# A change to a kernel

A Trainium2 kernel in Tile. Each change is traced through the code before it is run; then its result is given, and at the end why.

## The inputs

From the reference program:

~~~python
D_MODEL = 1024
BATCH = 1
SEQ = 512
DEPTH = 2
HEAD_DIM = 64
GRID_W = 64
Q_BLOCK = 128
EPS = 1e-6
NEG_BIG = -1e30
F_MIN = 1e-6
A_HEADS = 6
A_KV_HEADS = 2
ROPE_THETA = 10000.0
B_HEADS = 4
B_KEY_DIM = 64
B_CHUNK = 64
C_HEADS = 6
C_KV_HEADS = 2
C_BRANCHES = ((128, 1), (512, 4), (2048, 16))
D_FF = 2816
CONV_W = 3
A_W = A_HEADS * HEAD_DIM
B_W = B_HEADS * HEAD_DIM
B_K = B_HEADS * B_KEY_DIM
C_W = C_HEADS * HEAD_DIM
MIX_W = A_W + B_W + C_W
SPLITS = (A_W, A_KV_HEADS * HEAD_DIM, A_KV_HEADS * HEAD_DIM,
          B_K, B_K, B_K, B_W, B_W,
          C_W, C_KV_HEADS * HEAD_DIM, C_KV_HEADS * HEAD_DIM)
IN_W = sum(SPLITS)
DEPTH_2 = 1
CTX_LEN = 256
A_CHUNK = 2 * GRID_W
A_WIDTH = D_MODEL
A_GROUPS = 8
A_GROUP_DIM = A_WIDTH // A_GROUPS
GLA_HEADS = 4
GLA_DK = D_MODEL // 2
GLA_DV = D_MODEL
GLA_HEAD_K = GLA_DK // GLA_HEADS
GLA_HEAD_V = GLA_DV // GLA_HEADS
GLA_GATE_RANK = 16
GLA_TAU = 16.0
GLA_CHUNK = 64
N_EXPERTS = 16
N_EXPERT_GROUPS = 4
TOP_K = 2
def setup_inputs(seed=0):
    out = dict(first_inputs(seed))
    for name, value in second_inputs(seed + 1).items():
        if name != "x":
            out[name + "_2"] = value
    return out
def setup_inputs(seed=0):
    import zlib
    import numpy as np
    out = dict(_drawn_inputs(seed))
    spreads = {}
    factors = {'norm_g': 3.765,
     'a_q_norm': 8.0,
     'a_k_norm': 8.0,
     'b_out_norm': 5.973,
     'c_q_norm': 8.0,
     'c_k_norm': 8.0,
     'conv_b': 3.76,
     'ctx_2': 6.189,
     'c_ctx_2': 8.0,
     'b_mod_2': 3.534,
     'g_norm1_2': 8.0,
     'g_norm2_2': 38.08,
     'b_gate2_2': 6.697,
     'gla_norm_g_2': 184.089,
     'sgu_ln_g_2': 64.0,
     'sgu_ln_b_2': 143.262,
     'sgu_b_2': 64.0,
     'b_branch_2': 29.939,
     'b_router_2': 49.217,
     'g_final_2': 179.898}
    for name, (base, spread) in spreads.items():
        noise = np.random.default_rng([zlib.crc32(name.encode()), seed]).standard_normal(out[name].shape)
        drawn = base * np.exp(spread * noise) if base else spread * noise
        out[name] = __import__('jax').numpy.asarray(drawn.astype(out[name].dtype))
    for name, factor in factors.items():
        out[name] = (out[name] * factor).astype(out[name].dtype)
    return out
~~~

## The kernel

This version passes the check below. Parts that the changes do not touch are left out, as marked.

~~~python
import math
from contextlib import ExitStack, contextmanager, nullcontext
from itertools import chain
import numpy as np
import concourse.bass as bass
import concourse.tile as tile
from concourse import mybir
F32 = mybir.dt.float32
F32R = mybir.dt.float32r
I32 = mybir.dt.int32
BF16 = mybir.dt.bfloat16
AF = mybir.ActivationFunctionType
ALU = mybir.AluOpType
AX = mybir.AxisListType
PSUM = bass.MemoryType.PSUM
DRAM = bass.MemoryType.DRAM
P = 128
D = 1024
S = 512
KD = D // P
NT = S // P
# ... lines 22 to 27 left out
NCT = CTX // P
E = 16
DE = 1536
IN2 = 7200
EXTRA = 7
BLOCKS = E + EXTRA + 1
# ... lines 34 to 36 left out
def host_constants():
    out = {}
    out["c_ident"] = np.eye(P, dtype=np.float32)
    n_rows = S // 64
    row = np.repeat(np.arange(n_rows), 64).astype(np.float32)
    col = np.tile(np.arange(64), n_rows).astype(np.float32)
    inv = (np.float32(10000.0) ** (-np.arange(0, 32, 2, dtype=np.float32) / np.float32(32.0))).astype(np.float32)
    ar = (row[:, None] * inv).astype(np.float32)
    ac = (col[:, None] * inv).astype(np.float32)
    cos = np.concatenate([np.cos(ar), np.cos(ar), np.cos(ac), np.cos(ac)], axis=1)
    sin = np.concatenate([-np.sin(ar), np.sin(ar), -np.sin(ac), np.sin(ac)], axis=1)
    rope = np.stack([cos, sin], axis=1).astype(np.float32)
    out["c_rope"] = np.ascontiguousarray(rope.reshape(NT, P, 2, 64).transpose(1, 0, 2, 3))
    d = np.arange(P)[:, None] - (np.arange(896) - 384)[None, :]
    ad = np.abs(d)
    mult = ((ad <= 64).astype(np.float64) + ((ad <= 256) & (ad % 4 == 0)) + ((ad <= 1024) & (ad % 16 == 0)))
    slopes = (2.0 ** (-8.0 * np.arange(1, 7) / 6)).astype(np.float32)
    tab = np.where(mult[None] > 0, np.log(np.maximum(mult[None], 1.0)) - slopes[:, None, None].astype(np.float64) * ad[None],
                   NEG_BIG).astype(np.float32)
    out["c_bias"] = np.ascontiguousarray(tab)
    s = np.arange(P)[:, None]
    t = np.arange(P)[None, :]
    masks = []
    for h in LEVELS[1:]:
        masks.append((s // (2 * h) == t // (2 * h)) & (s // h != t // h))
    same8 = s // 8 == t // 8
    masks.append(same8 & (s <= t))
    masks.append(same8 & (s >= t))
    same64 = s // 64 == t // 64
    masks.append(same64 & (s <= t))
    masks.append(same64 & (s >= t))
    masks.append(s < t)
    out["c_mask"] = np.ascontiguousarray(np.stack(masks, axis=1).astype(np.float32))
    reset = np.ones((P, S), np.float32)
    reset[:, ::64] = 0.0
# ... lines 72 to 78 stand in the diff
    blk[64:, 1] = 1.0
    out["c_blk"] = blk
    return out
def rows(ap, n):
    return bass.AP(tensor=ap.tensor, offset=ap.offset, ap=[[P, n], [1, P]])
def bcast_rows(ap, n):
    return bass.AP(tensor=ap.tensor, offset=ap.offset, ap=[[0, P], [1, n]])
def alternate(*parts):
    parts = list(parts)
    while parts:
        parts = [p for p in parts if next(p, parts) is not parts]
class Split:
    def __init__(self, hi, lo):
        self.hi, self.lo = hi, lo
    def __getitem__(self, k):
        return Split(self.hi[k], self.lo[k])
class Kernel:
    def __init__(self, ctx, tc, aps):
        self.ctx, self.tc, self.nc, self.i = ctx, tc, tc.nc, aps
        pool = lambda name, bufs=1, **k: ctx.enter_context(tc.tile_pool(name=name, bufs=bufs, **k))
        self.main = pool("main")
        self.sm = pool("sm", 2)
        self.n = 0
        self.keep = pool("keep")
        self.table = self.hold = None
        self.hold_parts = []
        self.psum = None
        self.open_psum(("ps", 8))
# ... lines 107 to 113 stand in the diff
    def weight_pool(self, pool, un, bufs, parts=None):
        self.w, self.wp, self.un, self.wb = pool, parts or pool, un, bufs
    def raw(self):
        return self.w.tile([P, self.un], F32, tag="raw", bufs=self.wb[0], name=self.nm("raw"))
    def tmp(self):
        return self.sm.tile([P, S], F32, tag="t2", bufs=4, name=self.nm("t2"))
    def bank(self, tag="ps"):
        return self.psum.tile([P, 512], F32, tag=tag, bufs=self.banks[tag], name=self.nm(tag))
# ... lines 122 to 128 left out
    def open_work(self):
# ... lines 130 to 132 left out
        self.weight_pool(pool("w"), 1024, (4, 3))
    def close_work(self):
        self.work.close()
    def split(self, dst, src):
        self.nc.scalar.activation(dst.hi, src, AF.Copy)
        self.nc.vector.tensor_tensor(dst.lo, src, dst.hi.bitcast(F32), op=ALU.subtract)
    def mm3(self, out, l, r, start, stop):
        mm = self.nc.tensor.matmul
        mm(out, l.hi, r.hi, start=start, stop=False)
        mm(out, l.hi, r.lo, start=False, stop=False)
        mm(out, l.lo, r.hi, start=False, stop=stop)
    def unit(self, srcs, k, n):
        raw = self.raw()
        hi = self.wp.tile([P, self.un], F32R, tag="hi", bufs=self.wb[1], name=self.nm("hi"))
        lo = self.wp.tile([P, self.un], F32R, tag="lo", bufs=self.wb[1], name=self.nm("lo"))
        r3 = raw[:, :k * n].rearrange("p (k n) -> p k n", k=k)
        for c0, ap in srcs:
# ... lines 150 to 155 left out
            with self.tc.issue_after(self.hold) if self.hold is not None else nullcontext():
                self.last_load = self.nc.sync.dma_start(dst, ap).ins
        sp = Split(hi[:, :k * n], lo[:, :k * n])
        with ExitStack() as st:
            for ins in self.hold_parts.pop() if self.hold_parts else ():
                st.enter_context(self.tc.issue_after(ins))
            self.split(sp, raw[:, :k * n])
        f = lambda t: t.rearrange("p (k n) -> p k n", k=k)
        return Split(f(sp.hi), f(sp.lo))
# ... lines 165 to 167 left out
    def load_columns(self, name, aps, pool, dma):
        out, todo = [], list(aps)
        while todo:
            grp, used = [], 0
            while todo and used < P:
                ap, n = todo[0]
                m = min(n, P - used)
                grp.append((ap, m, used))
# ... lines 176 to 178 left out
                else:
                    todo[0] = (bass.AP(tensor=ap.tensor, offset=ap.offset + m * P, ap=[[1, (n - m) * P]]), n - m)
            t = pool.tile([P, P], F32, name=self.nm(name))
            for ap, m, u in grp:
                dma.dma_start(t[u:u + m, :], rows(ap, m))
            out.append((t, used))
        return out
    def columns(self, name, loaded, pool=None):
        nc = self.nc
        out = (pool or self.main).tile([P, sum(n for _, n in loaded)], F32, name=name)
# ... lines 189 to 195 left out
    def setup(self):
        nc, i = self.nc, self.i
        m = self.main
# ... lines 199 to 208 left out
    def gemv_load(self, w, c, pool):
        raws = []
        for kh in range(4):
            r = self.raw() if pool is None else pool.tile([P, 1024], F32, tag="graw", bufs=self.graws, name=self.nm("graw"))
            r3 = r.rearrange("p (k n) -> p k n", k=2)
            self.last_load = self.nc.sync.dma_start(r3, self.wview(w, 2 * kh, 2, c, 512)).ins
            raws += [r3[:, k, :] for k in range(2)]
        return raws
    def gemv(self, jobs, w, c0, n, pool=None):
        nc = self.nc
        for c in range(c0, c0 + n, 512):
            raws = self.gemv_load(w, c, pool)
            for dt, bias, dc, q in jobs:
                acc = self.tmp() if pool is None else pool.tile([P, S], F32, tag="gacc", bufs=2, name=self.nm("gacc"))
                for k, r in enumerate(raws):
# ... lines 224 to 231 left out
                cols = slice(dc + (c - c0) // P, dc + (c - c0) // P + 4)
                nc.vector.tensor_reduce(dt[:, cols], pt.rearrange("p (a b) -> p a b", a=4), axis=AX.X, op=ALU.add)
                nc.vector.tensor_tensor(dt[:, cols], dt[:, cols], bias[:, cols], op=ALU.add)
                yield
    def gemv_row(self, dt, bias, q, w, c, pool):
        nc = self.nc
        pr, pc = self.bank(), self.bank()
        for k, r in enumerate(self.gemv_load(w, c, pool)):
            nc.tensor.matmul(pr[0:1, :], self.sc[:, q + k:q + k + 1], r, start=k == 0, stop=k == 7)
        row = pool.tile([1, S], F32, tag="grow", bufs=2, name=self.nm("grow"))
        nc.scalar.activation(row, pr[0:1, :], AF.Copy)
        for j in range(4):
            nc.tensor.matmul(pc[:, j:j + 1], row[:, j * P:(j + 1) * P], self.ones[0:1, 0:1], start=True, stop=True)
        nc.vector.tensor_tensor(dt, pc[:, 0:4], bias, op=ALU.add)
    def store_x(self, k):
        self.nc.sync.dma_start(self.xD[k], self.xT[:, k, :])
    def load_x(self, pool):
        nc = self.nc
        self.xT = pool.tile([P, KD, S], F32, name="xT")
        ss, rs = (self.sm.tile([P, NT], F32, name=self.nm("ssx")) for _ in range(2))
# ... lines 252 to 254 left out
        for t in range(NT):
            sq = pool.tile([P, D], F32, tag="xsq", bufs=1, name=self.nm("xsq"))
# ... lines 257 to 266 left out
    def add_square(self, k, x=None):
# ... lines 268 to 271 left out
        else:
            sq = self.tmp()
# ... lines 274 to 278 left out
        self.nc.vector.tensor_scalar(v, src, scale, EPS, op0=ALU.mult, op1=ALU.add)
        self.nc.gpsimd.tensor_tensor(dst, v, self.half.to_broadcast([P, n]), op=ALU.pow)
    def norm_cols(self):
# ... lines 282 to 285 left out
        rs = self.sm.tile([P, NT], F32, tag="rs", name=self.nm("rs"))
# ... lines 287 to 294 left out
    def pair(self, name):
        return Split(self.hp.tile([P, KD, S], F32R, tag="hT_hi", name=self.nm(name + "_hi")),
                     self.hp.tile([P, KD, S], F32R, tag="hT_lo", name=self.nm(name + "_lo")))
    def modulated(self, a, b, rs=None, before=lambda k: None):
        nc = self.nc
        out = self.pair("hT")
        hi, lo = out.hi, out.lo
# ... lines 302 to 349 left out
        pt = self.bank()
# ... lines 351 to 380 left out
        pt = self.bank() if out is None else out
# ... lines 382 to 408 left out
    def mixers(self, l, h, units, between):
# ... lines 410 to 412 left out
        with tc.tile_pool(name=f"mx{l}", bufs=1, reuse_waits="tile") as M:
            vt = [M.tile([P, 512], F32, name=f"vt{l}_{t}") for t in range(NT)]
            with tc.tile_pool(name=f"pp{l}", bufs=1, reuse_waits="tile") as A:
# ... lines 416 to 462 left out
            with tc.tile_pool(name=f"mb{l}", bufs=1, side="right", reuse_waits="tile") as B:
                with tc.tile_pool(name=f"ma{l}", bufs=1, reuse_waits="tile") as A:
# ... lines 465 to 470 left out
    def mixer_b(self, l, B, M, sg, QQ, sil, vt, OT):
        nc = self.nc
        bank = lambda: self.bank("b")
# ... lines 474 to 483 left out
        tt = nc.vector.tensor_tensor
        gt = nc.gpsimd.tensor_tensor
        for j in range(2):
# ... lines 487 to 493 left out
            X = Xs[j]
# ... lines 495 to 516 left out
            R = {}
            for h in (32, 16, 8, 4):
                n = S // (2 * h)
                R[h] = M.tile([P, 2, n], F32, tag=f"R{h}", bufs=2, name=self.nm("R"))
# ... lines 521 to 524 left out
            for hh in range(2):
# ... lines 526 to 541 left out
                    e = B.tile([P, S], F32, tag="E", bufs=8, name=self.nm("E"))
# ... lines 543 to 555 left out
                qd = B.tile([P, S], F32, tag="E", bufs=8, name=self.nm("qd"))
                kd = B.tile([P, S], F32, tag="E", bufs=8, name=self.nm("kd"))
# ... lines 558 to 590 left out
                for n, h in enumerate((32, 16, 8)):
# ... lines 592 to 601 left out
                gt(diag, diag, w4(Z), op=ALU.add)
                ATs.append(AT)
# ... lines 604 to 610 left out
            sq = B.tile([P, S], F32, tag="arg", bufs=2, name=self.nm("osq"))
            nc.scalar.activation(sq, po, AF.Square)
            og = OT[:, 3 + j, :]
            nc.scalar.activation(og, po, AF.Copy, scale=self.g_b[l])
            pc = bank()
            for t in range(NT):
                nc.tensor.matmul(pc[:, 2 * t:2 * t + 2], sq[:, win(t)], self.blk, start=True, stop=True)
            rs = self.sm.tile([P, 2 * NT], F32, tag="rsb", name=self.nm("rsb"))
            self.rstd_cols(rs, pc[:, :2 * NT], 1.0 / 64)
            tt(og, og, self.spread(rs, "b", sq), op=ALU.mult)
# ... lines 621 to 627 left out
    def attention_tables(self, l, A, which):
        nc, i = self.nc, self.i
        g = A.tile([P, 2, 64], F32, tag="gqk", bufs=2, name=self.nm("gqk"))
        for d, n in enumerate(("q", "k")):
            nc.sync.dma_start(g[:, d, :], bcast_rows(i[f"{which}_{n}_norm"][l], 64))
# ... lines 633 to 645 left out
    def attention_prep(self, A, t, raw, g, tab, dst):
# ... lines 647 to 649 left out
        sq = y
        nc.scalar.activation(sq, raw, AF.Square)
        ss = self.sm.tile([P, 8], F32, tag="ss", name=self.nm("ss"))
        nc.vector.tensor_reduce(ss, h3(sq), axis=AX.X, op=ALU.add)
        rs = self.sm.tile([P, 8], F32, tag="rsq", name=self.nm("rsq"))
        self.rstd_cols(rs, ss, 1.0 / 64)
        nc.vector.tensor_tensor(h3(xn), h3(raw), rs[:, :, None].to_broadcast([P, 8, 64]), op=ALU.mult)
        hs = ((slice(0, 6), 6, 0), (slice(6, 8), 2, 1))
# ... lines 658 to 672 left out
        nc.scalar.activation(qs[:, :, 0, :].bitcast(F32R), y3[:, 0:6], AF.Copy)
        nc.vector.tensor_tensor(qs[:, :, 1, :].bitcast(F32R), y3[:, 0:6], qs[:, :, 0, :], op=ALU.subtract)
        nc.scalar.activation(ks[:, :, 0, 0, :].bitcast(F32R), y3[:, 6:8], AF.Copy)
        nc.vector.tensor_tensor(ks[:, :, 1, 0, :].bitcast(F32R), y3[:, 6:8], ks[:, :, 0, 0, :], op=ALU.subtract)
# ... lines 677 to 679 left out
        for c, n in ((0, 4), (4, 4), (8, 2)):
# ... lines 681 to 686 left out
            else:
                nc.scalar.activation(o, x, AF.Copy)
    def attention(self, A, which, QK, vt, OT):
        nc, i = self.nc, self.i
        rot = which == "a"
        win = lambda t: slice(t * P, (t + 1) * P)
        for p in range(3):
            heads = (2 * p, 2 * p + 1)
            bt = []
            if not rot:
                for h in heads:
                    b = A.tile([P, 896], F32, tag="bias", bufs=3, name=self.nm("bias"))
                    nc.sync.dma_start(b, i["c_bias"][h])
                    bt.append(b)
            sums = self.sm.tile([P, 2 * NT], F32, tag="sums", name=self.nm("sums"))
            po = self.bank("po")
            for t in range(NT):
                PT = A.tile([P, NT, 2, P], F32, tag="PT", bufs=3, name=self.nm("PT"))
                for n, h in enumerate(heads):
# ... lines 706 to 710 left out
                    st = self.sm.tile([P, 2], F32, tag="st", bufs=6, name=self.nm("st"))
                    pr = A.tile([P, S], F32, tag="pr", bufs=4, name=self.nm("pr"))
                    su = sums[:, 2 * t + n:2 * t + n + 1]
                    if rot:
                        nc.vector.tensor_reduce(st[:, 0:1], sc, axis=AX.X, op=ALU.max, negate=True)
                        nc.scalar.activation(pr, sc, AF.Exp, bias=st[:, 0:1], accum_out=su)
                    else:
                        o = 384 - t * P
                        nc.vector.tensor_tensor_reduce(pr, sc, bt[n][:, o:o + S], 1.0, NEG_BIG, ALU.add, ALU.max,
                                                       st[:, 1:2])
                        nc.vector.tensor_scalar(st[:, 0:1], st[:, 1:2], -1.0, None, op0=ALU.mult)
                        nc.scalar.activation(pr, pr, AF.Exp, bias=st[:, 0:1], accum_out=su)
                    pt = self.bank("pt")
# ... lines 724 to 730 stand in the diff
                for c in range(NT):
                    for n, h in enumerate(heads):
                        v0 = (0 if rot else 384) + 64 * (h // 3)
                        nc.tensor.matmul(po[64 * n:64 * n + 64, win(t)], vt[c][:, v0:v0 + 64], PT[:, c, n, :],
                                         start=c == 0, stop=c == NT - 1)
                yield
            r = self.sm.tile([P, 2 * NT], F32, tag="rsum", name=self.nm("rsum"))
            nc.vector.reciprocal(r, sums)
            dst = OT[:, (0 if rot else 5) + p, :]
            nc.scalar.activation(dst, po, AF.Copy)
            wide = A.tile([P, S], F32, tag="pr", bufs=4, name=self.nm("wide"))
            nc.vector.tensor_tensor(dst, dst, self.spread(r, "pt", wide), op=ALU.mult)
    def residual(self, k, pt, g):
        self.nc.vector.scalar_tensor_tensor(self.xT[:, k, :], pt, g[:, k:k + 1], self.xT[:, k, :],
                                            op0=ALU.mult, op1=ALU.add)
    def out_proj(self, w, h, g, pool=None):
        prev = None
        for k in range(KD):
            u = self.unit([(0, self.wview(w, 0, 8, k * P, P))], 8, P)
            if pool is None:
                self.nc.sync.dma_start(self.xT[:, k, :], self.xD[k])
            pt = self.proj_fm(u, 0, h)
            if pool is None:
                self.residual(k, pt, g)
                self.add_square(k)
# ... lines 756 to 762 stand in the diff
            prev = x
        if pool is not None:
            self.token_columns(KD - 1, prev)
    def ffn(self, l, h, g, between):
        tc, nc, i = self.tc, self.nc, self.i
        cw, cb = self.cw[l], self.cb[l]
        with tc.tile_pool(name=f"ff{l}", bufs=1, reuse_waits="tile") as F:
            f0 = 0
            for nf in (6, 6, 5, 5):
                G = Split(F.tile([P, 6, S], F32R, tag="g_hi", bufs=2, name=self.nm("g_hi")),
                          F.tile([P, 6, S], F32R, tag="g_lo", bufs=2, name=self.nm("g_lo")))
# ... lines 774 to 777 left out
                for f in range(f0, f0 + nf):
                    ab = []
                    for c in (f, NF + f):
                        pt = pts.pop(c) if c in pts else self.proj_fm(up(c), 0, h)
                        t = F.tile([P, S], F32, tag="cv", bufs=4, name=self.nm("cv"))
                        s = lambda x: x[:, c:c + 1]
                        nc.scalar.activation(t, pt, AF.Identity, bias=s(cb), scale=s(cw[1]))
# ... lines 785 to 788 left out
                        ab.append(t)
# ... lines 790 to 804 left out
    def first_block(self):
        tc, i = self.tc, self.i
        xpool = lambda l: tc.tile_pool(name=f"xp{l}", bufs=1, reuse_waits="tile")
        with tc.tile_pool(name="c1", bufs=1) as c1:
            with xpool(0) as X:
                self.open_psum(("ps", 6), ("tp", 2))
                rs = self.load_x(X)
# ... lines 812 to 828 left out
                h = self.modulated(a, m[:, 0:8], rs, columns)
# ... lines 830 to 835 left out
            for l in range(2):
# ... lines 837 to 842 left out
                with xpool(l + 1) as X:
                    self.xT = X.tile([P, KD, S], F32, name=f"xT{l}")
# ... lines 845 to 849 left out
                    with tc.tile_pool(name=f"gv{l}", bufs=1, reuse_waits="tile") as V:
# ... lines 851 to 866 left out
    def second_setup(self, pool):
        i, m = self.i, self.main
# ... lines 869 to 880 left out
    def tables(self, name):
        with self.late():
            ins = self.nc.scalar.preload_act_table_set(name)
        self.table = self.tc.keep_in_program_order(ins).ins
# ... lines 885 to 902 left out
        nc.scalar.activation(e, e, AF.Exp, scale=-1.0)
# ... lines 904 to 910 left out
    def context(self):
        tc, nc, i = self.tc, self.nc, self.i
        w = i["w_in_2"][0]
        with tc.tile_pool(name="cx", bufs=1, reuse_waits="tile") as C:
# ... lines 915 to 917 left out
            ss = self.sm.tile([P, NCT], F32, tag="ssc", name="ssc")
            rs = self.sm.tile([P, NCT], F32, tag="rsc", name="rsc")
            xs = []
            for t in range(NCT):
                x = C.tile([P, D], F32, name=f"ctx{t}")
                nc.sync.dma_start(x, i["ctx_2"][0, t * P:(t + 1) * P, :])
                sq = C.tile([P, D], F32, tag="csq", bufs=1, name=self.nm("csq"))
# ... lines 925 to 972 left out
    def gla(self, C, h, ob):
        nc, i = self.nc, self.i
        w = i["w_in_2"][0]
        tt = nc.vector.tensor_tensor
# ... lines 977 to 1011 left out
        def attend(hd, gs, q, k):
# ... lines 1013 to 1059 left out
            ss = self.sm.tile([P, NT], F32, tag="sso", name=self.nm("sso"))
            rs = self.sm.tile([P, NT], F32, tag="rso", name=self.nm("rso"))
            on = C.tile([P, NT, 256], F32, tag="on", bufs=1, name=self.nm("on"))
# ... lines 1063 to 1101 left out
    def sgu(self, h, vz, sT):
        tc, nc, i = self.tc, self.nc, self.i
        w = i["w_in_2"][0]
        with tc.tile_pool(name="sgu", bufs=1, reuse_waits="tile") as C:
# ... lines 1106 to 1119 left out
            for t in range(NT):
# ... lines 1121 to 1125 left out
                for c in range(2):
                    sq = self.tmp()
# ... lines 1128 to 1140 left out
            for g in range(8):
                pm = self.bank()
# ... lines 1143 to 1150 left out
    def second_mixer(self, h):
# ... lines 1152 to 1160 left out
        with tc.tile_pool(name="ob", bufs=1, reuse_waits="tile") as O:
            ob = O.tile([P, KD, S], F32, name="ob")
            with tc.tile_pool(name="vz", bufs=1, reuse_waits="tile") as V:
# ... lines 1164 to 1166 left out
                for j in range(KD):
# ... lines 1168 to 1170 left out
                    else:
                        nc.scalar.activation(ob[:, j, :], pt, AF.Copy)
                self.context()
                for c in range(2):
                    pts = self.proj_tm(self.chunk_units(w, [(1024 + 512 * c, 512)]), h)
                    for t in range(NT):
# ... lines 1177 to 1179 left out
                        else:
                            nc.scalar.activation(o, pts[t], AF.Copy)
# ... lines 1182 to 1186 left out
                with tc.tile_pool(name="gla", bufs=1, reuse_waits="tile") as C:
                    self.gla(C, h, ob)
                self.open_psum(("ps", 8))
                with tc.tile_pool(name="st", bufs=1, reuse_waits="tile") as T:
                    sT = pair(T, "sT")
                    self.sgu(h, vz, sT)
                    with tc.tile_pool(name="og", bufs=1, reuse_waits="tile") as G:
# ... lines 1194 to 1198 left out
                        for c in range(KD):
                            m = mT[:, c, :]
                            for j, (wb, x) in enumerate((("w_branch_a_2", sT), ("w_branch_b_2", og))):
# ... lines 1202 to 1213 left out
        self.raws = self.ctx.enter_context(tc.tile_pool(name="moe_raw", bufs=1, reuse_waits="tile"))
        with tc.tile_pool(name="x2", bufs=1, reuse_waits="tile") as R:
            self.tokens_setup(R)
            self.out_proj(i["w_out_2"][0], ms, self.mod2[:, 16:24], R)
            self.hold = self.last_load
            self.close_work()
            self.parts = self.ctx.enter_context(tc.tile_pool(name="moe_parts", bufs=1, side="right", reuse_waits="tile"))
            with tc.tile_pool(name="rt", bufs=1, reuse_waits="tile") as R:
                self.tokens(R)
    def rt(self, pool, n):
        return pool.tile([P, NT, n], F32, name=self.nm("rt"))
    def first_max(self, pool, val, n):
        nc = self.nc
        mx, ix = (pool.tile([P, NT], F32, name=self.nm("mx")) for _ in range(2))
        nc.vector.tensor_reduce(mx, val, axis=AX.X, op=ALU.max)
        eq = self.rt(pool, n)
        nc.vector.tensor_tensor(eq, val, mx[:, :, None].to_broadcast([P, NT, n]), op=ALU.is_equal)
        nc.vector.scalar_tensor_tensor(eq, eq, -64.0, self.iota64[:, None, :n].to_broadcast([P, NT, n]),
                                       op0=ALU.mult, op1=ALU.add)
        nc.vector.tensor_reduce(ix, eq, axis=AX.X, op=ALU.min)
        return mx, ix
    def route(self, pool, lg):
        nc = self.nc
        tt, ts, red, stt = (nc.vector.tensor_tensor, nc.vector.tensor_scalar, nc.vector.tensor_reduce,
                            nc.vector.scalar_tensor_tensor)
        col = lambda n=NT: pool.tile([P, n], F32, name=self.nm("rc"))
        bc = lambda a, n: a[:, :, None].to_broadcast([P, NT, n])
        per_e = lambda a: a[:, None, :].to_broadcast([P, NT, E])
        mx = col()
        red(mx, lg, axis=AX.X, op=ALU.max)
        tt(lg, lg, bc(mx, E), op=ALU.subtract)
        pr = self.rt(pool, E)
        with self.late():
            self.first_exp = nc.scalar.activation(pr, lg, AF.Exp).ins
        sm = col()
        red(sm, pr, axis=AX.X, op=ALU.add)
        nc.vector.reciprocal(sm, sm)
        tt(pr, pr, bc(sm, E), op=ALU.mult)
# ... lines 1252 to 1258 left out
        tt(gs, gs, gp, op=ALU.max)
        _, gi = self.first_max(pool, gs, 4)
        sel = self.rt(pool, E)
        tt(sel, per_e(self.grp), bc(gi, E), op=ALU.is_equal)
        tt(pr, pr, sel, op=ALU.mult)
        stt(pr, sel, -1.0, pr, op0=ALU.add, op1=ALU.add)
        m, both = [], pool.tile([P, 2, NT, E], F32, name="one_hot")
        oh = [both[:, c] for c in range(2)]
        for c in range(2):
            mm, j = self.first_max(pool, pr, E)
            o = oh[c]
            tt(o, per_e(self.iota), bc(j, E), op=ALU.is_equal)
            if c == 0:
                stt(pr, o, -4.0, pr, op0=ALU.mult, op1=ALU.add)
            m.append(mm)
        A = pool.tile([P, NT, E], BF16, name="chosen")
        tt(A, oh[0], oh[1], op=ALU.add)
# ... lines 1276 to 1283 left out
        nb, cum, d = col(E), col(E), col(E)
        ts(nb, pn[:, :E], float(P), None, op0=ALU.is_gt)
        for n in (2, 3):
            stt(nb, pn[:, :E], float(n * P), nb, op0=ALU.is_gt, op1=ALU.add)
        nc.vector.tensor_tensor_scan(cum, self.ones[:, :E], nb, 0.0, ALU.mult, ALU.add)
        tt(d, cum, nb, op=ALU.subtract)
        stt(d, d, float(P), self.past, op0=ALU.mult, op1=ALU.add)
        rank = pk[:, :NT * E].rearrange("p (t e) -> p t e", e=E)
        S1, S2 = self.rt(pool, E), self.rt(pool, E)
        tt(S1, rank, per_e(self.first), op=ALU.add)
        stt(S2, rank, float(P), per_e(d), op0=ALU.is_ge, op1=ALU.mult)
        tt(S1, S1, S2, op=ALU.add)
        q, sl, lane, block = pool.tile([P, 2, NT, E], F32, name="slot_e"), col(2 * NT), col(2 * NT), col(2 * NT)
        by = lambda a, n: a[:, :, None].to_broadcast([P, 2 * NT, n])
        tt(q, both, S1[:, None].to_broadcast([P, 2, NT, E]), op=ALU.mult)
        red(sl, q.rearrange("p c t e -> p (c t) e"), axis=AX.X, op=ALU.add)
        after = pool.tile([P, 2 * NT, BLOCKS + 1], F32, name="from_block")
# ... lines 1301 to 1328 stand in the diff
            bf = col(8)
            red(bf[:, :EXTRA], be, axis=AX.X, op=ALU.add)
# ... lines 1331 to 1338 stand in the diff
        a, b = self.main.tile([P, KD], F32, name="tok_a"), self.mod2[:, 24:32]
        nc.vector.tensor_copy(a, self.scale_col(self.g2, self.mod2[:, 32:40]))
        self.tok_a, self.tok_b = a, b
        load = lambda name, shape, src: self.nc.sync.dma_start(t := R.tile(shape, F32, name=name), src) and t
        self.wr = load("w_router", [P, KD, E], i["w_router_2"].rearrange("(k p) e -> p k e", p=P))
        br = load("b_router", [P, E], bcast_rows(i["b_router_2"], E))
        w = (E, E, E, E, BLOCKS + 1, P, 2 * NT, P)
        t = load("route", [P, sum(w)], i["c_route"])
        self.iota, self.grp, self.iota64, self.past, self.starts, self.lanes, self.ids, U = (
            t[:, sum(w[:n]):sum(w[:n + 1])] for n in range(8))
        self.first = self.starts[:, :E]
        self.earlier, self.ones16 = (R.tile([P, P], BF16, name=n) for n in ("earlier16", "ones16"))
# ... lines 1351 to 1358 left out
        self.xtok = self.keep.tile([P, NT, D], F32, tag="k", name="xtok")
        self.pl = [self.bank() for _ in range(NT)]
    def token_columns(self, k, x):
        nc = self.nc
        pt = self.bank()
        for t in range(NT):
            nc.tensor.transpose(pt[:, t * P:(t + 1) * P], x[:, t * P:(t + 1) * P], self.ident)
        nc.scalar.activation(self.xtok[:, :, k * P:(k + 1) * P], pt.rearrange("p (t c) -> p t c", t=NT), AF.Copy)
# ... lines 1367 to 1369 left out
    def tokens(self, R):
        nc = self.nc
        self.tables("exp_and_others")
        rs = self.norm_cols()
        lg = self.rt(R, E)
        for t in range(NT):
            nc.vector.scalar_tensor_tensor(lg[:, t, :], self.pl[t][:, :E], rs[:, t:t + 1], self.br,
                                           op0=ALU.mult, op1=ALU.add)
        rest = self.route(R, lg)
        tok = R.tile([P, NT, D], F32, name="tok")
        for t in range(NT):
            with self.tc.issue_after(self.first_exp):
                self.last_row = nc.scalar.activation(tok[:, t, :], self.xtok[:, t, :], AF.Copy, scale=rs[:, t:t + 1]).ins
# ... lines 1383 to 1390 left out
            nc.vector.tensor_copy(dst[:, 512 * g:512 * g + 512], pt)
    def turn(self, d, src, ab=None):
        pt = self.bank()
        for j in range(4):
            self.nc.tensor.transpose(pt[:, j * P:(j + 1) * P], src[:, j * P:(j + 1) * P], self.ident)
        p4 = pt.rearrange("p (a b) -> p a b", a=4)
        if ab is not None:
            x = self.tmp().rearrange("p (a b) -> p a b", a=4)
            bc = [c[:, :, None].to_broadcast([P, 4, P]) for c in ab]
            self.nc.vector.tensor_tensor(x, p4, bc[0], op=ALU.mult)
            self.nc.gpsimd.tensor_tensor(x, x, bc[1], op=ALU.add)
            p4 = x
        self.nc.scalar.activation(d.hi, p4, AF.Copy)
        self.nc.vector.tensor_tensor(d.lo, p4, d.hi.bitcast(F32), op=ALU.subtract)
    def take(self, pool, row, xb):
        self.nc.gpsimd.indirect_dma_start(out=xb, out_offset=None, in_=self.xs,
                                          in_offset=bass.IndirectOffsetOnAxis(ap=row, axis=0),
                                          bounds_check=S - 1, oob_is_err=False)
        xT = Split(pool.tile([P, KD, P], F32R, tag="x_hi", bufs=1, name=self.nm("x_hi")),
                   pool.tile([P, KD, P], F32R, tag="x_lo", bufs=1, name=self.nm("x_lo")))
        for g in range(2):
# ... lines 1412 to 1418 stand in the diff
            for k0 in range(0, k, 4):
                u = self.unit([(0, self.wview(w, k0, 4, c, 512))], 4, 512)
                for j in range(4):
                    self.mm3(pt, act(k0 + j), u[:, j, :], k0 + j == 0, k0 + j == k - 1)
                if k0 == 0 and early is not None:
                    early()
# ... lines 1425 to 1431 stand in the diff
            nc.scalar.activation(hg, g, AF.Silu)
            u = product(wu, x_of, KD, 512 * c)
            nc.vector.tensor_tensor(hg, u, hg, op=ALU.mult)
# ... lines 1435 to 1498 stand in the diff
        self.setup()
        self.open_work()
        h = self.first_block()
        self.second_mixer(h)
        self.experts()
        self.finish()
_INS = ['x', 'c', 'w_ada', 'b_ada', 'norm_g', 'w_in', 'a_q_norm', 'a_k_norm', 'b_lb', 'b_out_norm', 'c_q_norm',
# ... lines 1506 to 1508 left out
        'w_exp_gate_2', 'w_exp_up_2', 'w_exp_down_2', 'g_final_2']
def kernel(**inputs):
# ... lines 1511 to 1514 left out
    every = {n: np.ascontiguousarray(inputs[n]) for n in _INS}
    every.update(host_constants())
    for name, a in every.items():
        arrays[f"in_{name}_dram"] = a
        aps[name] = nc.dram_tensor(f"in_{name}_dram", a.shape, mybir.dt.from_np(a.dtype), kind="ExternalInput").ap()
    aps["out"] = nc.dram_tensor("out_0_dram", (1, S, D), F32, kind="ExternalOutput").ap()
# ... lines 1521 to 1525 left out
~~~

## The check

Each version is built for the chip and then run in the instruction-level simulator with its race detector on. The run must end, and the outputs must be finite and agree with the reference within bounds. A version can fail by a data race, a semaphore race, a deadlock, NaN or inf, wrong values, a read of memory that it has not written, or a refusal by the build. The simulator fills memory that was never written with NaN and refuses most reads of bytes that still belong to an earlier tile. Tile gives a tile its slot at its first write; tiles of one tag take their slots in the order in which the code first writes them, while other ready work may be reordered; a deadlock over slots is found when the kernel is built.

## Change 1, to the kernel above

~~~diff
--- before.py
+++ after.py
@@ -72,7 +72,8 @@
     out["c_reset"] = reset
     e = np.arange(E)
     row = np.concatenate([e, e // 4, e + 64, P * (E - 1 - e), P * np.arange(BLOCKS + 1), np.arange(P) - P])
-    ids = 1 + np.arange(2 * NT)[None, :] * P + np.arange(P)[:, None]
+    ids = 1 + (np.arange(2 * NT) % NT)[None, :] * P + np.arange(P)[:, None]
+    out["c_token"] = np.arange(S, dtype=np.float32)
     out["c_route"] = np.concatenate([np.tile(row, (P, 1)), ids, s < t], axis=1).astype(np.float32)
     blk = np.zeros((P, 2), np.float32)
     blk[:64, 0] = 1.0
@@ -107,7 +108,6 @@
         self.dr = pool("dr", 1, space=DRAM)
         self.xD = self.dr.tile([KD, P, S], F32, name="xD")
         self.xs = self.dr.tile([S, D], F32, name="xs")
-        self.ys = self.dr.tile([2 * S, D], F32, name="ys")
     def nm(self, s):
         self.n += 1
         return f"{s}_{self.n}"
@@ -724,7 +724,7 @@
                     for c in range(NT):
                         nc.tensor.transpose(pt[:, win(c)], pr[:, win(c)], self.ident)
                     x = pt.rearrange("p (c q) -> p c q", c=NT)
-                    if (2 * t + n) % 4 == 1:
+                    if (2 * t + n) % 8 == 1:
                         nc.vector.tensor_copy(PT[:, :, n, :], x)
                     else:
                         nc.scalar.activation(PT[:, :, n, :], x, AF.Copy)
@@ -756,7 +756,7 @@
                 continue
             if prev is not None:
                 self.token_columns(k - 1, prev)
-            x = pool.tile([P, S], F32, tag="x2", bufs=3, name=self.nm("x2"))
+            x = pool.tile([P, S], F32, tag="x2", bufs=5, name=self.nm("x2"))
             self.last_load = self.nc.sync.dma_start(x, self.xD[k]).ins
             self.nc.vector.scalar_tensor_tensor(x, pt, g[:, k:k + 1], x, op0=ALU.mult, op1=ALU.add)
             self.add_square(k, x)
@@ -1301,28 +1301,31 @@
         tt(after, self.starts[:, None, :].to_broadcast([P, 2 * NT, BLOCKS + 1]), by(sl, BLOCKS + 1), op=ALU.is_le)
         red(block, after, axis=AX.X, op=ALU.add)
         stt(lane, block, float(-P), sl, op0=ALU.mult, op1=ALU.add)
-        B = pool.tile([P, 2 * NT, BLOCKS], F32R, name="of_block")
-        tt(B, after[:, :, :BLOCKS], after[:, :, 1:], op=ALU.subtract)
-        tt(B, B.bitcast(F32), by(self.ids, BLOCKS), op=ALU.mult)
+        of_block, B = pool.tile([P, 2 * NT, BLOCKS], F32, name="of_block"), pool.tile([P, 2 * NT, BLOCKS], F32R, name="ids_b")
+        tt(of_block, after[:, :, :BLOCKS], after[:, :, 1:], op=ALU.subtract)
+        tt(B, of_block, by(self.ids, BLOCKS), op=ALU.mult)
         R = pool.tile([P, 2 * NT, P], F32R, name="of_lane")
-        pm = self.bank()
         for c in range(2):
             h = slice(NT * c, NT * c + NT)
             tt(R[:, h], self.lanes[:, None, :].to_broadcast([P, NT, P]), by(lane, P)[:, h], op=ALU.is_equal)
+        pm = self.bank()
         for j in range(2 * NT):
             nc.tensor.matmul(pm[:, :BLOCKS], R[:, j, :], B[:, j, :], start=j == 0, stop=j == 2 * NT - 1)
-        self.rows = self.main.tile([P, 2, BLOCKS], I32, name="rows")
-        second = col(BLOCKS)
-        ts(second, pm[:, :BLOCKS], float(S) + 0.5, float(-S), op0=ALU.is_ge, op1=ALU.mult)
-        stt(self.rows[:, 0, :], pm[:, :BLOCKS], -1.0, second, op0=ALU.add, op1=ALU.add)
-        self.last_route = ts(self.rows[:, 1, :], pm[:, :BLOCKS], -1.0, None, op0=ALU.add).ins
+        self.rows = self.main.tile([P, BLOCKS], I32, name="rows")
+        self.last_route = ts(self.rows, pm[:, :BLOCKS], -1.0, None, op0=ALU.add).ins
         def rest():
-            self.wt = [self.main.tile([P, NT], F32, name=f"wt{c}") for c in range(2)]
-            r = col()
+            self.slot = self.main.tile([P, 2, BLOCKS], F32, name="slot")
+            ts(self.slot[:, 0, :], pm[:, :BLOCKS], -1.0, None, op0=ALU.add)
+            r, w = col(), pool.tile([P, 2, NT], F32, name="weights")
             tt(r, m[0], m[1], op=ALU.add)
             nc.vector.reciprocal(r, r)
             for c in range(2):
-                tt(self.wt[c], m[c], r, op=ALU.mult)
+                tt(w[:, c], m[c], r, op=ALU.mult)
+            tt(of_block, of_block, by(w.rearrange("p c t -> p (c t)"), BLOCKS), op=ALU.mult)
+            pw = self.bank()
+            for j in range(2 * NT):
+                nc.tensor.matmul(pw[:, :BLOCKS], R[:, j, :].bitcast(F32), of_block[:, j, :], start=j == 0, stop=j == 2 * NT - 1)
+            nc.vector.tensor_copy(self.slot[:, 1, :], pw[:, :BLOCKS])
             be = pool.tile([P, EXTRA, E], F32, name="blk_e")
             tt(be, cum[:, None, :].to_broadcast([P, EXTRA, E]),
                self.iota[:, :EXTRA, None].to_broadcast([P, EXTRA, E]), op=ALU.is_le)
@@ -1331,8 +1334,8 @@
             nc.vector.tensor_copy(bf[:, EXTRA:], cum[:, E - 1:E])
             self.blocks = self.main.tile([1, 8], I32, name="blocks")
             nc.vector.tensor_copy(self.blocks, bf[0:1])
-            self.rowsD = self.dr.tile([P, 2, BLOCKS], I32, name="rowsD")
-            nc.gpsimd.dma_start(self.rowsD, self.rows)
+            self.slotD = self.dr.tile([P, 2, BLOCKS], F32, name="slotD")
+            nc.gpsimd.dma_start(self.slotD, self.slot)
         return rest
     def tokens_setup(self, R):
         nc, i = self.nc, self.i
@@ -1412,7 +1415,14 @@
             k = slice(4 * g, 4 * g + 4)
             self.turn(xT[:, k, :], xb[:, 512 * g:512 * g + 512], (self.tok_a[:, k], self.tok_b[:, k]))
         return xT
-    def expert(self, pool, xT, row, wg, wu, wd, following=lambda: None):
+    def combine(self, pool, y, hot, c):
+        for t in range(NT):
+            pt = self.bank()
+            for n, part in enumerate((y.hi, y.lo)):
+                self.nc.tensor.matmul(pt, hot[:, t * P:(t + 1) * P], part, start=n == 0, stop=n == 1)
+            x = self.xtok[:, t, 512 * c:512 * c + 512]
+            self.nc.vector.tensor_tensor(x, pt, x, op=ALU.add)
+    def expert(self, pool, xT, slot, wg, wu, wd, early=None, following=lambda: None):
         nc = self.nc
         def product(w, act, k, c, early=None):
             pt = self.bank()
@@ -1425,7 +1435,7 @@
             return pt
         x_of = lambda k: xT[:, k, :]
         h_of = lambda k: hT[k // 4][:, k % 4, :]
-        hT, early = [], None
+        hT = []
         for c in range(3):
             g = product(wg, x_of, KD, 512 * c, early)
             hg = pool.tile([P, 512], F32, tag="hg", bufs=2, name=self.nm("hg"))
@@ -1435,64 +1445,60 @@
             hT.append(Split(pool.tile([P, 4, P], F32R, tag="h_hi", bufs=4, name=self.nm("h_hi")),
                             pool.tile([P, 4, P], F32R, tag="h_lo", bufs=4, name=self.nm("h_lo"))))
             early = lambda d=hT[c], src=hg: self.turn(d, src)
-        y = pool.tile([P, D], F32, tag="y", bufs=1, name=self.nm("y"))
+        hot = pool.tile([P, S], F32R, tag="hot", bufs=1, name=self.nm("hot"))
+        nc.gpsimd.tensor_scalar(hot, self.token, slot[0], None, op0=ALU.is_equal)
         for c in range(2):
-            pt = product(wd, h_of, DE // P, 512 * c, early if c == 0 else None)
+            pt = product(wd, h_of, DE // P, 512 * c, early)
             if c == 0:
                 out = following()
-            o = slice(512 * c, 512 * c + 512)
-            nc.scalar.activation(y[:, o], pt, AF.Copy)
-            nc.gpsimd.tensor_tensor(y[:, o], y[:, o], self.gt[:, o], op=ALU.mult)
-        st = nc.gpsimd.indirect_dma_start(out=self.ys, out_offset=bass.IndirectOffsetOnAxis(ap=row, axis=0),
-                                          in_=y, in_offset=None, bounds_check=2 * S - 1, oob_is_err=False)
-        for p in self.stores:
-            self.tc.declare_no_dep(st.ins, p, reason="rows of other tokens or choices")
-        self.stores.append(st.ins)
-        return out
+            y32 = pool.tile([P, 512], F32, tag="y", bufs=2, name=self.nm("y"))
+            y = Split(pool.tile([P, 512], F32R, tag="y_hi", bufs=2, name=self.nm("y_hi")),
+                      pool.tile([P, 512], F32R, tag="y_lo", bufs=2, name=self.nm("y_lo")))
+            nc.scalar.activation(y32, pt, AF.Copy, scale=slot[1])
+            nc.gpsimd.tensor_tensor(y32, y32, self.gt[:, 512 * c:512 * c + 512], op=ALU.mult)
+            nc.scalar.activation(y.hi, y32, AF.Copy)
+            nc.gpsimd.tensor_tensor(y.lo, y32, y.hi.bitcast(F32), op=ALU.subtract)
+            early = lambda y=y, c=c: self.combine(pool, y, hot, c)
+        return early, out
     def experts(self):
         tc, nc, i = self.tc, self.nc, self.i
         wg, wu, wd = (i[n][0] for n in ("w_exp_gate_2", "w_exp_up_2", "w_exp_down_2"))
         with tc.tile_pool(name="moe", bufs=1, reuse_waits="tile") as M:
-            self.weight_pool(self.raws, 2048, (11, 3), self.parts)
+            self.weight_pool(self.raws, 2048, (9, 3), self.parts)
             self.gt = M.tile([P, D], F32, name="gt2")
             self.row_of(self.gt, self.mod2[:, 40:48])
+            self.token = M.tile([P, S], F32, name="token")
+            nc.scalar.dma_start(self.token, bcast_rows(i["c_token"], S))
             self.hold_parts = [(self.last_route, self.last_row)] * 3
             xb = M.tile([P, D], F32, name="xb")
             nc.gpsimd.memset(xb, 0.0)
-            self.stores = []
-            take = lambda e: self.take(M, self.rows[:, 0, e:e + 1], xb)
-            xT = take(0)
+            take = lambda e: self.take(M, self.rows[:, e:e + 1], xb)
+            xT, left = take(0), None
             for e in range(E):
-                xT = self.expert(M, xT, self.rows[:, 1, e:e + 1], wg[e], wu[e], wd[e],
-                                 lambda: take(e + 1) if e + 1 < E else None)
+                left, xT = self.expert(M, xT, [self.slot[:, n, e:e + 1] for n in range(2)], wg[e], wu[e], wd[e], left,
+                                       lambda: take(e + 1) if e + 1 < E else None)
                 self.hold = None
+            left()
+            self.g_final = self.raw()[:, :D]
+            nc.sync.dma_start(self.g_final, bcast_rows(i["g_final_2"], D))
             n = nc.values_load(self.blocks[0:1, EXTRA:EXTRA + 1], min_val=0, max_val=EXTRA)
             with tc.For_i(0, n, 1) as b:
-                self.stores = []
                 e = nc.values_load(self.blocks[0:1, bass.ds(b, 1)], min_val=0, max_val=E - 1)
                 f = lambda w: w[bass.ds(e, 1)].rearrange("o k n -> (o k) n")
-                r = M.tile([P, 2, 1], I32, name="more_rows")
-                nc.sync.dma_start(r, self.rowsD[:, :, bass.ds(b + E, 1)])
-                self.expert(M, self.take(M, r[:, 0, :], xb), r[:, 1, :], f(wg), f(wu), f(wd))
+                slot, row = M.tile([P, 2, 1], F32, name="more_slot"), M.tile([P, 1], I32, name="more_rows")
+                nc.sync.dma_start(slot, self.slotD[:, :, bass.ds(b + E, 1)])
+                nc.vector.tensor_copy(row, slot[:, 0, :])
+                self.expert(M, self.take(M, row, xb), [slot[:, n, :] for n in range(2)], f(wg), f(wu), f(wd))[0]()
     def finish(self):
         tc, nc, i = self.tc, self.nc, self.i
         with tc.tile_pool(name="fin", bufs=1, reuse_waits="tile") as F:
-            gf = F.tile([P, D], F32, name="g_final")
-            nc.sync.dma_start(gf, bcast_rows(i["g_final_2"], D))
             for t in range(NT):
-                y = []
-                for c in range(2):
-                    r = F.tile([P, D], F32, tag=f"yr{c}", bufs=NT, name=self.nm("yr"))
-                    nc.sync.dma_start(r, self.ys[S * c + t * P:S * c + (t + 1) * P, :])
-                    y.append(r)
-                x = self.xtok[:, t, :]
-                for c in range(2):
-                    nc.vector.scalar_tensor_tensor(x, y[c], self.wt[c][:, t:t + 1], x, op0=ALU.mult, op1=ALU.add)
+                x, sq = self.xtok[:, t, :], F.tile([P, D], F32, tag="sq", bufs=2, name=self.nm("sq"))
                 ss = self.sm.tile([P, 1], F32, tag="ssf", name=self.nm("ssf"))
                 rs = self.sm.tile([P, 1], F32, tag="rsf", name=self.nm("rsf"))
-                nc.scalar.activation(y[1], x, AF.Square, accum_out=ss)
+                nc.scalar.activation(sq, x, AF.Square, accum_out=ss)
                 self.rstd_cols(rs, ss, 1.0 / D)
-                nc.vector.scalar_tensor_tensor(x, x, rs, gf, op0=ALU.mult, op1=ALU.mult)
+                nc.vector.scalar_tensor_tensor(x, x, rs, self.g_final, op0=ALU.mult, op1=ALU.mult)
                 nc.sync.dma_start(i["out"][0, t * P:(t + 1) * P, :], x)
     def build(self):
         tc = self.tc
~~~

### Trace

1. The hunks, in order.
   - Constants: `ids` wraps modulo NT, and `c_token` is added with shape (512,).
   - `ys` is dropped from DRAM.
   - The PT copy selector goes from `% 4` to `% 8`.
   - Tag `x2` goes from 3 to 5 bufs.
   - `route`: an F32 `of_block` and an F32R `B`; one `rows` [P, 24]; `slot` [P, 2, 24]; a second accumulation into bank `pw`; `slotD` replaces `rowsD`.
   - `combine` is new. `expert` gains `slot` and `early`, tags `hot`, `y_hi`, `y_lo`, and loses the scatter.
   - `experts`: raw bufs go from 11 to 9; `token`, `left`, `g_final` in a raw slot, and the loop's `more_slot` and `more_rows`.
   - `finish`: the ys loads and weighting go; `sq` is added.

2. ids. Columns j = 0..7 are c*NT + t, as `q.rearrange("p c t e -> p (c t) e")` orders them. For j = 0, p = 0 the id is 1; for j = 5, p = 3 it is 1 + 128 + 3 = 132 (the old value was 644); for j = 7, p = 127 it is 512. Subtracting 1 gives tokens 0..511. An empty lane sums to 0, hence -1. Each (lane, block) has at most one contributor, so the sum is a single id. These integers are smaller than the 1024 reached before.

3. Is a second-choice row now lost because the `second` correction is gone? That correction subtracted S for ids above 512. The wrapped ids never exceed 512, so `ts(self.rows, pm, -1.0)` yields the gather row itself.

4. `2t + n` runs over 0..7. Before, 1 and 5 went to VectorE; now only 1 does, and 5 takes the `else`. Both write the same `PT[:, :, n, :]` from the same `pt`. A choice of engine only.

5. Is `of_block` changed before `B` reads it? `B` is formed as `tt(B, of_block, by(self.ids, ...))` in `route`; the in-place `tt(of_block, of_block, by(w...))` is in `rest`, later in program order on VectorE, and Tile tracks that hazard. `w` [P, 2, 4] flattens to 8 columns in (c t) order, matching j. Both `w[:, 0]` and `w[:, 1]` are written before the flattened read.

6. `pw`: both operands are F32, `R[:, j, :].bitcast(F32)` and `of_block[:, j, :]`; K = 128 tokens, M = 128 lanes, N = 24. It starts at j = 0 and stops at j = 7 in a bank of its own, so its start flag cannot clear `pm`'s bits (the Trainium skill's PSUM page: a clear covers the bank written). `pm` stays live until `ts(self.slot[:, 0, :], pm...)`, ahead of `pw`. The `pl` banks had their printed reads before `route`, so eight banks hold this. Both halves of `slot` are written before `slotD` is stored.

7. The call of `rest` is in left-out lines of `tokens`. The previous version also needed `rest` for `wt` and `blocks`, so this relies on the same unseen line.

8. Expert 0: `early` is None, so `product(wg, ..., 0)` calls nothing. After c = 0, 1, 2 `early` is the turn of hT[c]. Down c = 0 calls the turn of hT[2] after k0 = 0; hT[2] is first needed at k = 8, after that turn. `early` then becomes combine of y0. Down c = 1 calls it. The returned closure is combine of y1, bound by `y=y, c=c`, with `hot` from that call's frame. Expert 1 runs it in its first product. Expert 15's goes to `left()`. In the dynamic loop `[0]()` runs it inside the trip. All 2 * 16 halves plus the extras are added once.

9. Does `hot`, with bufs=1, deadlock? `hot` of e+1 is first written after e+1's three up products; `left` of e, its last reader, is written in the first of these. The release does not depend on the new tile. For `y_hi` with two slots: y0 is read in down c = 1 before y1's first write, and y1 is read before the next expert's pair. `x_hi` with one slot is refilled by `following()`, after up c = 2 read it. No cycle appears.

10. Banks during `combine`: a product's open `pt` takes one, and four combine banks are used and released by VectorE adds. Every tile has its own bank, so interleaved groups do not clear each other. `hot[:, t*128:(t+1)*128]` is [128 slots, 128 tokens], `part` is [128, 512], the output 512 fp32: exactly one 2 KiB bank.

11. Values: `hot` compares tokens 0..511 with `slot[0]`; -1 matches nothing. A skipped gather leaves finite older rows in `xb`, memset at first, and weight 0 kills them. `y32` is weight times product, then times `gt`; hi + lo restores it, and 1.0 times each adds back to `xtok`, which `tokens` read earlier for `tok`. A token's two choices land from different blocks, both as tracked VectorE adds. The gather reads `xs` in DRAM, untouched by these.

12. Operands: GpSimd reads `self.token`, `slot[0]`, `y32`, `self.gt`, `y.hi` and writes `hot`, `y32`, `y.lo`, all SBUF; `pt` goes only to ScalarE and VectorE. The skill's GPSIMD page forbids PSUM, and none is named. F32R as a GpSimd output is shown by no printed line and the Trainium skill does not say; a builder objection there cannot be excluded. Hardware for `is_equal` with a [P, 1] scalar on this engine is likewise only assumed.

13. `token` is loaded from `c_token`, which `every.update(host_constants())` declares as an input. `bcast_rows` gives steps [0,128],[1,512] over 512 floats: inside.

14. Does `g_final` in a `raw` slot starve the loop? It lives from after `left()` to `finish`, over every trip. Nine slots less one leaves eight, and each `unit` releases its raw after the split. Slots come from the free pool, so a loop tile need not wait for that one slot. `raws` is opened on `self.ctx`, so closing `moe` does not free it.

15. Loop: `slot` [P, 2, 1] from `slotD` column b + 16, at most 22 of 24. `row` is a cast of whole numbers to I32. `slotD` is a tracked DRAM tile written in `rest`.

16. Space per partition in `experts`: raws shrink by 2 * 8 = 16 KiB; `token` 2, `hot` 2, `y_hi`/`y_lo` 8 add 12, and `y` stays at 4. During `x2` the growth is 4 KiB against the smaller raws. Net shrinkage.

17. `finish`: `sq` is written by ScalarE and only `ss` is used; `x` has been written by every combine. The `ys` scatter's waits went with its readers.

18. Forecast: no failing access is found. The riskiest one is the long-lived `g_final` slot across the loop, closed by free-pool allocation and eight remaining slots; the residual doubt is the GpSimd F32R outputs at build. A pass is expected.

Verdict before the run: it passes the check (chance of passing: 80 in 100).

### Result

The version deadlocked.

~~~text
DeadlockException: Deadlock detected!
Tile raw_4568_23929 (needed by I-23873, BassTileLoopBlock from kernel.py::1485) is waiting for a slot of tag 'raw' of pool 'moe_raw' (bufs=9); only 1 of that tag's slots is held (by raw_4560_23857), but this control-flow block can't start until as many are free as its body uses.
If the tiles on a line above must be live at the same time, raise bufs= for their tag or give some of them another tag.
  line 1527, in kernel: with tile.TileContext(nc, schedule_with_timeline_sim=True) as tc:
~~~

## Trying a fix

The loop block cannot start: it needs as many free `raw` slots as its body uses, and `raw_4560_23857` holds one of nine. The held tile is `g_final`. Counting `nm` from it, the trip's `take` names x_hi, x_lo, two banks and two t2 tiles (4561 to 4566), the first product's bank is 4567, and its first unit's raw is 4568, the waiting tile. One `expert` makes 6 gate, 6 up and 6 down units, 18 raws, so the body rotates through all nine slots. `g_final` is read only in `finish`, after the loop: a cycle. Step 14's eight remaining slots do not satisfy this rule. The change's early `self.raw()` set it off. No raw may stay live across the loop. Taking it after the loop costs no space; a tag of its own would add 4 KiB.

~~~diff
--- before.py
+++ after.py
@@ -1480,6 +1480,4 @@
                 self.hold = None
             left()
-            self.g_final = self.raw()[:, :D]
-            nc.sync.dma_start(self.g_final, bcast_rows(i["g_final_2"], D))
             n = nc.values_load(self.blocks[0:1, EXTRA:EXTRA + 1], min_val=0, max_val=EXTRA)
             with tc.For_i(0, n, 1) as b:
@@ -1490,4 +1488,6 @@
                 nc.vector.tensor_copy(row, slot[:, 0, :])
                 self.expert(M, self.take(M, row, xb), [slot[:, n, :] for n in range(2)], f(wg), f(wu), f(wd))[0]()
+            self.g_final = self.raw()[:, :D]
+            nc.sync.dma_start(self.g_final, bcast_rows(i["g_final_2"], D))
     def finish(self):
         tc, nc, i = self.tc, self.nc, self.i
~~~

Before the loop every raw now ends with its unit's split, so all nine slots can be free. Afterwards `g_final` takes one slot of `moe_raw`, which stays open through `finish`. No tile or byte is added, and no other persistent tile shares a tag with the body. What remains is a second fault that the build error hid, in the combine or the loop's slot reads; the printed lines show none. Chance of passing: 86 in 100.

The patched version passed the check.

The pass confirms that the loop can start once `g_final` is taken after it; it does not test the two moved lines separately, and the patched version was not run on a chip. The patch cures the fault for the check. It gives up the load's place ahead of the loop, hence its possible overlap with the trips. A tile of its own tag in `moe_raw` would keep that place for 4 KiB.

## Why change 1 failed

The rule that decides the case comes from the message: where its body uses none of the tiles that already hold slots of a tag, a control-flow block starts only when as many slots of that tag are free as its body uses, so a release planned for after the block cannot help it. Before the change nothing printed broke this rule: `finish` loaded `gf` from pool `fin`, after the loop, and no raw lived across the trips.

On a chip. The build stops while the instructions are being ordered, so no program exists and nothing reaches a chip.

The trace in hindsight. Step 14 reached the right lines and closed them wrongly: "Slots come from the free pool, so a loop tile need not wait for that one slot." It assumed that a loop body takes slots one at a time, as straight-line code does, and it never counted the body's raws.

The printed code showed a tile written before `For_i`, read after it, and of the tag the body cycles through. The message states the rule for this loop: it must find as many `raw` slots free at its start as its body uses. Step 18 then named this very access as the riskiest and repeated the false closure.

Step 9 traced releases only in straight-line order, so its "No cycle appears" does not cover the loop. It also places the run of `left` in the first up product, while `early` is passed to the gate product `product(wg, x_of, KD, 512 * c, early)` and not to the up product; the order it needs still holds.

The builder doubt of step 12 did not stop this version, and the patched version passed with the GpSimd writes of `hot` and `y.lo` unchanged.

To carry over. When a change writes a tile before a `For_i`, does not use it in the loop and uses it last after the loop, in work that must follow the loop, count the slots of its tag that are held so and the slots that the loop body uses: if the two together exceed `bufs`, the loop cannot start, however soon the body's own tiles are released.
